# A change to a kernel

A Trainium2 kernel in Tile. Each change is traced through the code before it is run; then its result is given, and at the end why.

## The inputs

From the reference program:

~~~python
D_MODEL = 2048
BATCH = 1
SEQ = 256
DEPTH = 2
DEC_BATCH = 8
DEC_SEQ = 8
PAST_LEN = 2048
PAGE_SIZE = 128
A_HEADS = 8
A_HEAD_DIM = D_MODEL // 16
A_WIDTH = A_HEADS * A_HEAD_DIM
MOBA_BLOCK = 256
MOBA_TOPK = 3
MOBA_Q_CHUNK = 32
REL_BUCKETS = 32
REL_MAX_DIST = 128
B_HEADS = 4
B_HEAD_DIM = D_MODEL // 8
B_WIDTH = B_HEADS * B_HEAD_DIM
MLSTM_CHUNK = 64
C_WIDTH = D_MODEL
CONV_K = 3
N_EVEN = (DEPTH + 1) // 2
N_ODD = DEPTH // 2
EVEN_SPLITS = (A_WIDTH,) * 4 + (B_WIDTH,) * 5 + (B_HEADS, B_HEADS)
EVEN_IN = sum(EVEN_SPLITS)
EVEN_MIX = A_WIDTH + B_WIDTH
ODD_IN = 4 * C_WIDTH
ALPHA = (2.0 * DEPTH) ** 0.25
BETA = (8.0 * DEPTH) ** -0.25
LN_EPS = 1e-5
kernel_name = 'moba_mlstm_shortconv_deepnorm_step'
~~~

The reference program's inputs, by name, type and shape:

~~~text
x_prompt: float32 [1, 256, 2048]
x_sample: float32 [8, 8, 2048]
cache_k: float32 [1, 160, 128, 8, 128]
cache_v: float32 [1, 160, 128, 8, 128]
page_table: int32 [8, 16]
state_C: float32 [1, 8, 4, 256, 256]
state_n: float32 [1, 8, 4, 256]
state_m: float32 [1, 8, 4]
state_conv: float32 [1, 8, 2, 2048]
w_in_even: float32 [1, 2048, 9224]
w_out_even: float32 [1, 2048, 2048]
mlstm_gate_bias: float32 [1, 8]
mlstm_norm_g: float32 [1, 1024]
rel_bias: float32 [8, 32]
w_in_odd: float32 [1, 2048, 8192]
w_out_odd: float32 [1, 2048, 2048]
conv_w: float32 [1, 3, 2048]
ln_g: float32 [2, 2048]
ln_b: float32 [2, 2048]
~~~

## The kernel

This version passes the check below. Parts that the changes do not touch are left out, as marked.

~~~python
import math
from contextlib import ExitStack
import concourse.bass as bass
import concourse.tile as tile
from concourse import mybir
from concourse._compat import with_exitstack
F32 = mybir.dt.float32
F32R = mybir.dt.float32r
I32 = mybir.dt.int32
AF = mybir.ActivationFunctionType
OP = mybir.AluOpType
AX = mybir.AxisListType
# ... lines 13 to 15 left out
T = 256
NB = 8
NS = 8
N = T + NB * NS
KT = D // 128
AH = 8
BH = 4
DK = 256
NPG = 16
NPOOL = 160
NEG = -1e30
ALPHA = (2.0 * 2) ** 0.25
EPS = 1e-5
SCALE = 128 ** -0.5
EVEN_TILES = 73
N_TILES = EVEN_TILES + 16 + 64 + 16
C_ID, C_CM, C_SM, C_LT, C_OB, C_END = 0, 128, 256, 320, 384, 392
S_LG, S_LB, S_NG, S_CW, S_GB, S_M0, S_REL, S_HIST, S_END = 0, 32, 64, 72, 120, 122, 130, 138, 394
HOLD = "hold"
# ... lines 35 to 38 left out
BETWEEN = 4
SLACK = 0.1
LATE = 3.5
def _rev(ap, first, n):
    return bass.AP(tensor=ap.tensor, offset=ap.offset + first, ap=[list(ap.ap[0]), [-1, n]])
def _free(ap, off, dims):
    return bass.AP(tensor=ap.tensor, offset=ap.offset + off, ap=[list(ap.ap[0])] + [list(d) for d in dims])
class Plan:
    def __init__(self):
        self.pe = self.act = self.dve = self.dma = self.t = 0.0
    def spend(self, engine, cost):
        self.t = max(getattr(self, engine), self.t) + cost
        setattr(self, engine, self.t)
        self.t += 0.1
# ... lines 53 to 58 left out
class Metered:
    def __init__(self, plan, engine, obj, fixed, rate):
        self.__dict__.update(plan=plan, engine=engine, obj=obj, cost=(fixed, rate))
    def __getattr__(self, name):
        return self.plan.metered(self.engine, getattr(self.obj, name), *self.cost)
class Chain:
    def __init__(self, plan):
        self.plan = plan
        self.queue = []
        self.urgent = []
        self.done = set()
        self.names = set()
        self.held = False
        self.t = 0.0
    def add(self, name, gen):
        self.names.add(name)
        self.queue.append((name, gen, self.plan.t))
    def add_urgent(self, name, gen):
        self.urgent.append((name, gen, self.plan.t))
    def step(self, paced=False):
        while self.queue or self.urgent:
# ... lines 80 to 84 left out
            if paced and (t > self.plan.pe + SLACK or self.plan.dve > self.plan.pe + LATE):
                return False
            self.plan.t = t
            try:
                self.held = next(gen) is HOLD
                self.t = self.plan.t
                return True
            except StopIteration:
                self.t = self.plan.t
                self.held = False
                self.done.add(name)
                self.queue.pop(0)
        return False
    def until(self, name):
        while name not in self.done:
            assert self.queue or self.urgent, name
            self.step()
    def flush(self):
        while self.step():
            pass
@with_exitstack
def trunk_kernel(ctx, tc, x_in, kc, vc, pages, cst_in, seg_in, hot_in, small_in, c0_in, n0_in, w_in,
                 y_out, k_out, v_out, cp_out, cs_out, n_out, m_out, conv_out):
    nc = tc.nc
# ... lines 109 to 116 stand in the diff
        plan.spend("pe", 0.11)
        plan.t -= 0.1
        nc.tensor.transpose(out, in_, identity)
    ctx.enter_context(tc.manual_schedule())
    pc = ctx.enter_context(tc.tile_pool(name="pc", bufs=1))
    px = ctx.enter_context(tc.tile_pool(name="px", bufs=1))
    st = ctx.enter_context(tc.tile_pool(name="st", bufs=1))
    ps = ctx.enter_context(tc.tile_pool(name="ps", bufs=1, space=PSUM))
    dr = ctx.enter_context(tc.tile_pool(name="dr", bufs=1, space=DRAM))
    def bank(tag, bufs, shape=(128, 512)):
        return ps.tile(list(shape), F32, name=tag, tag=tag, bufs=bufs)
    lin_bank = lambda: bank("lin", 2)
    kv_bank = lambda: bank("kv", 3)
    a_bank = lambda: bank("mA", 1)
    b_bank = lambda: bank("mB", 1)
    c_bank = lambda: bank("mC", 1)
    cst = pc.tile([128, C_END], F32, name="cst")
    small = pc.tile([128, S_END], F32, name="small")
    pt = pc.tile([1, NB * NPG], I32, name="pt")
    eps = pc.tile([128, 1], F32, name="eps")
    ones = pc.tile([128, 128], F32, name="ones")
    ident = cst[:, C_ID:C_ID + 128]
    cmask = cst[:, C_CM:C_CM + 128]
    smask = cst[:, C_SM:C_SM + 64]
    ltri = cst[:, C_LT:C_LT + 64].rearrange("p (i j) -> p i j", i=8)
    onb = cst[:, C_OB:C_OB + 8]
    Xh = px.tile([128, KT, N], F32R, name="Xh")
    Xl = px.tile([128, KT, N], F32R, name="Xl")
    M = px.tile([128, KT, N], F32, name="M")
    def split(h, l, src):
        act(h, src, AF.Copy)
        dve.tensor_tensor(l, src, h.bitcast(F32), op=OP.subtract)
    items = []
    podd = {}
    LIN = "lin"
    class Lin:
        def __init__(self, ct, post, tag=LIN, x=None, n=N):
            self.ct, self.post, self.tag, self.x, self.n, self.ps = ct, post, tag, x or even_x, n, None
# ... lines 155 to 161 stand in the diff
            self.split = split
    def lin_load(ct, half):
# ... lines 164 to 175 stand in the diff
                kt = half * 8 + k
                c = slice(k * 128, k * 128 + 128)
                xh, xl = lt.x(kt)
                mm(o, lhsT=h[:, c], rhs=xh, start=kt == 0, stop=False)
                mm(o, lhsT=h[:, c], rhs=xl, start=False, stop=False)
                mm(o, lhsT=l[:, c], rhs=xh, start=False, stop=kt == KT - 1)
                if k == 3:
                    between()
        return f
    def lin_items(lt):
        return [Item(lin_load(lt.ct, half), lin_pe(lt, half), (lambda lt=lt: lt.post(lt.ps[:, :lt.n])) if half else None)
                for half in range(2)]
    def group_items(lts, step):
        out = []
        for half in range(2):
            its = [Item(lin_load(lt.ct, half), None, (lambda lt=lt: lt.post(lt.ps[:, :N])) if half else None)
                   for lt in lts]
            def pe(hls, between, half=half):
                if half == 0:
                    for lt in lts:
                        lt.ps = lin_bank() if lt.tag == LIN else kv_bank()
                for k0 in range(0, 8, step):
                    for lt, (h, l) in zip(lts, hls):
                        for k in range(k0, k0 + step):
                            kt = half * 8 + k
                            c = slice(k * 128, k * 128 + 128)
                            o = lt.ps[:, :N]
                            xh, xl = lt.x(kt)
                            mm(o, lhsT=h[:, c], rhs=xh, start=kt == 0, stop=False)
                            mm(o, lhsT=h[:, c], rhs=xl, start=False, stop=False)
                            mm(o, lhsT=l[:, c], rhs=xh, start=False, stop=kt == KT - 1)
# ... lines 207 to 210 left out
    A, B, C = Chain(plan), Chain(plan), Chain(plan)
    nc.scalar.preload_act_table_set("natural_log_exp_and_others")
    dve.memset(ones, 1.0 / D)
    dve.memset(eps, EPS)
    warm = b_bank()
    for _ in range(13):
        mm(warm[:, :128], lhsT=ones, rhs=ones, start=True, stop=True)
    def x_load(a, b):
        nc.sync.dma_start(M[:, a:b, :], x_in[:, a:b, :])
# ... lines 220 to 231 stand in the diff
    kT = p1_.tile([128, AH, N], F32, name="kT")
    vp = p1_.tile([128, 2, AH, 128], F32, name="vp")
    early = pa_.tile([128, 2048 + 128], F32, name="S", tag="S", bufs=2)
    hot = early[:32, 0:1024]
    rel = dr.tile([8, 512], F32, name="rel")
    def bias_rows():
        r = b_bank()
        mm(r[:8, :512], lhsT=small[:32, S_REL:S_REL + 8], rhs=hot[:, :512], start=True, stop=True)
        yield HOLD
# ... lines 241 to 249 stand in the diff
            act(qT[:, h, :], p[:, :T], AF.Copy)
            dve.tensor_copy(qs[:, h, :], p[:, T:])
        return f
    k_seen = [0]
# ... lines 254 to 261 stand in the diff
    def post_v(h):
        def f(p):
            if h >= 2:
                B.until(f"v{h - 2}")
            v = p1_.tile([128, N], F32, name="vstage", tag="vstage", bufs=2)
            act(v, p, AF.Copy)
            nc.gpsimd.dma_start(v_out[h], v)
            B.add(f"v{h}", v_natural(h, v))
        return f
    def v_natural(h, v):
        yield
        t = b_bank()
        transpose(t[:, 0:128], v[:, 0:128], ident)
        transpose(t[:, 128:256], v[:, 128:256], ident)
        transpose(t[:64, 256:384], v[:, 256:320], ident)
# ... lines 277 to 285 stand in the diff
        act(out, out, AF.Exp, scale=-1.0)
        act(out, out, AF.Ln, bias=1.0)
        yield
        dve.scalar_tensor_tensor(out, p, 0.0, out, op0=OP.min, op1=OP.subtract)
        yield
        act(out if last is None else last, out, AF.Exp)
        yield
    def gate_tile():
        return podd["p"].tile([128, N], F32, name="sg", tag="sg", bufs=2) if podd else pa_.tile([128, N], F32, name="sg", tag="sg")
    def post_ga(h):
        def g(p):
            sg = gate_tile()
            yield from sigmoid(p, sg)
            dve.tensor_tensor(M[:, h, :], p, sg, op=OP.mult)
            B.add(f"attn{h}", prompt_head(h))
        return lambda p: C.add(f"post{cga[h]}", g(p))
    def prompt_head(h):
        bt = p1_.tile([128, 256], F32, name="bt", tag="bt", bufs=2)
        nc.gpsimd.dma_start(bt, bass.AP(tensor=rel.tensor, offset=rel.offset + 512 * h, ap=[[1, 128], [1, 256]]))
        s = b_bank()
        mm(s[:, 0:128], lhsT=qT[:, h, 0:128], rhs=kT[:, h, 0:128], start=True, stop=True)
        mm(s[:, 128:384], lhsT=qT[:, h, 128:256], rhs=kT[:, h, 0:256], start=True, stop=True)
        yield HOLD
        S = p1_.tile([128, 384], F32, name="pS", tag="pS")
        st4 = p1_.tile([128, 8], F32, name="st4", tag="st4", bufs=2)
        dve.scalar_tensor_tensor(S[:, 0:128], s[:, 0:128], SCALE, _rev(bt, 127, 128), op0=OP.mult, op1=OP.add)
        dve.scalar_tensor_tensor(S[:, 128:384], s[:, 128:384], SCALE, _rev(bt, 255, 256), op0=OP.mult, op1=OP.add)
        dve.tensor_reduce(st4[:, 0:1], S[:, 0:128], axis=AX.X, op=OP.max, negate=True)
        dve.tensor_reduce(st4[:, 1:2], S[:, 128:384], axis=AX.X, op=OP.max, negate=True)
        yield
        act(S[:, 0:128], S[:, 0:128], AF.Exp, bias=st4[:, 0:1], accum_out=st4[:, 2:3])
        act(S[:, 128:384], S[:, 128:384], AF.Exp, bias=st4[:, 1:2], accum_out=st4[:, 3:4])
        yield
        dve.reciprocal(st4[:, 4:6], st4[:, 2:4])
        dve.tensor_scalar(S[:, 0:128], S[:, 0:128], st4[:, 4:5], None, op0=OP.mult)
        dve.tensor_scalar(S[:, 128:384], S[:, 128:384], st4[:, 5:6], None, op0=OP.mult)
        yield
        t = b_bank()
        for j in range(3):
            transpose(t[:, j * 128:j * 128 + 128], S[:, j * 128:j * 128 + 128], ident)
        yield HOLD
        P = p1_.tile([128, 384], F32, name="pP", tag="pP")
        act(P, t[:, :384], AF.Copy)
        yield
        o = b_bank()
        mm(o[:, 0:256], lhsT=vp[:, 0, h, :], rhs=P[:, 0:256], start=True, stop=False, skip_group_check=True)
        mm(o[:, 128:256], lhsT=vp[:, 1, h, :], rhs=P[:, 256:384], start=False, stop=True, skip_group_check=True)
# ... lines 333 to 431 stand in the diff
        wi = w.rearrange("p (i j) -> p i j", i=8)
        wi2 = w2.rearrange("p (i j) -> p i j", i=8)
        gj = G[:, None, :].to_broadcast([128, 8, 8])
        gi = G[:, :, None].to_broadcast([128, 8, 8])
        dve.tensor_tensor(wi, gj, gi, op=OP.is_gt)
        dve.tensor_tensor(wi2, gj, gi, op=OP.is_equal)
        dve.tensor_tensor(wi2, wi2, ltri, op=OP.mult)
        dve.tensor_tensor(w, w, w2, op=OP.add)
        dve.tensor_reduce(r[:, 0:8], wi, axis=AX.X, op=OP.add)
        dve.tensor_scalar(r[:, 8:16], r[:, 0:8], 2.5, NEG, op0=OP.is_ge, op1=OP.mult)
        yield
        dve.tensor_reduce(r[:, 16:20], S[:, :1024].rearrange("p (n k) -> p n k", n=4), axis=AX.X, op=OP.max)
        yield
        dve.tensor_reduce(r[:, 20:24], S[:, 1024:2048].rearrange("p (n k) -> p n k", n=4), axis=AX.X, op=OP.max)
        yield
        dve.tensor_reduce(r[:, 24:25], S[:, 2048:2112], axis=AX.X, op=OP.max)
        dve.tensor_tensor(r[:, 16:24], r[:, 16:24], r[:, 8:16], op=OP.add)
        dve.tensor_reduce(r[:, 25:26], r[:, 16:25], axis=AX.X, op=OP.max, negate=True)
        dve.tensor_scalar(r[:, 32:40], r[:, 8:16], r[:, 25:26], None, op0=OP.add)
        yield
        for n in range(8):
            act(S[:, n * 256:n * 256 + 256], S[:, n * 256:n * 256 + 256], AF.Exp, bias=r[:, 32 + n:33 + n],
                accum_out=r[:, 40 + n:41 + n])
            if n % 2:
                yield
# ... lines 457 to 553 stand in the diff
    written = {}
    qm, km = {}, {}
    def open_mlstm():
        B.flush()
        p1.__exit__(None, None, None)
        ml.pool = tc.tile_pool(name="p2", bufs=1)
        ml.p = ml.pool.__enter__()
        ml.ST = ml.p.tile([128, 448], F32, name="dt", tag="dt")[:, 0:N]
        ml.seg = ml.p.tile([128, 3, DK], F32, name="hn", tag="hn").rearrange("p j d -> p (j d)")[0:4, 0:2 * N]
        ml.n0 = ml.p.tile([128, BH, 2, NB], F32, name="n0")
# ... lines 564 to 571 left out
        ml.ks = ml.p.tile([128, DK], F32R, name="kws")
        ml.vs = ml.p.tile([128, 2, DK], F32R, name="vms")
# ... lines 574 to 576 left out
        ml.on = ml.p.tile([128, 8], F32R, name="on")
        act(ml.on, onb, AF.Copy)
# ... lines 579 to 581 left out
    def post_gate(p):
        P2 = ml.p
        g6 = M[:, 10:16, :]
# ... lines 585 to 587 left out
        act(gi, p[0:4], AF.Identity, bias=small[0:4, S_GB:S_GB + 1])
        act(gf, p[32:36], AF.Identity, bias=small[0:4, S_GB + 1:S_GB + 2])
        dve.scalar_tensor_tensor(t, gf, -1.0, gf, op0=OP.mult, op1=OP.max)
        yield
        act(t, t, AF.Exp, scale=-1.0)
        act(t, t, AF.Ln, bias=1.0)
        yield
        dve.scalar_tensor_tensor(lf, gf, 0.0, t, op0=OP.min, op1=OP.subtract)
        dve.tensor_tensor_scan(bb, ml.seg[:, 0:N], lf, 0.0, op0=OP.mult, op1=OP.add)
        a = ml.ST[0:4, :]
        dve.tensor_tensor(a, gi, bb, op=OP.subtract)
# ... lines 599 to 601 left out
        s8 = lambda ap, o: _free(ap, T + o, [[8, 8]])
        dve.tensor_tensor(s8(am, 0), s8(a, 0), m0, op=OP.max)
        dve.tensor_tensor_scan(Mx, ml.seg[:, N:2 * N], am, NEG, op0=OP.add, op1=OP.max)
# ... lines 605 to 695 left out
    def mlstm_head(hd):
# ... lines 697 to 753 left out
        for j, (c, n) in enumerate(TOK):
# ... lines 755 to 761 left out
            else:
                mm(o, lhsT=dt[:64, 384:448], rhs=vn[:64, 2, :257], start=True, stop=False, skip_group_check=True)
                for kt in range(2):
                    mm(t[:64, 256:257], lhsT=ml.qn[:, kt, :], rhs=vn[:, 0, 256:257], start=False, stop=False,
                       skip_group_check=True)
# ... lines 767 to 797 left out
        act(rs, var, AF.Ln, bias=eps)
        act(rs, rs, AF.Exp, scale=-0.5)
# ... lines 800 to 903 left out
        act(y, var, AF.Ln, bias=eps)
        act(y, y, AF.Exp, scale=-0.5)
# ... lines 906 to 919 left out
        its[0].before = fn
# ... lines 921 to 925 left out
    ct = 0
# ... lines 927 to 931 left out
    cq, ck, cv, cga = take(8), take(8), take(8), take(8)
# ... lines 933 to 938 left out
    def first_load(raw):
        begun.append(raw)
        if len(begun) == 3:
            for kind, a, b in START:
                if kind == "x":
                    x_load(a, b)
                else:
                    c = slice(512 * b, 512 * b + 512)
                    nc.sync.dma_start(begun[a][:, c], w_in[cq[a], 0][:, c])
    def first_split(h, l, raw):
        begun.append((h, l, raw))
        if len(begun) == 6:
            for kind, a, b in START:
                if kind == "x":
                    x_split(a, b)
                else:
                    c = slice(512 * b, 512 * b + 512)
                    split(*(t[:, c] for t in begun[3 + a]))
    def load_8(raw, load=lin_load(cq[0], 1)):
        x_load(8, 12)
        load(raw)
    def load_12(raw, load=lin_load(cq[2], 1)):
        load(raw)
        x_load(12, 16)
        for t, src in ((small, small_in), (pt, pages), (hot, hot_in), (cst, cst_in)):
            nc.sync.dma_start(t, src)
    items += group_items(first[:3], 4)
    for it in items[:3]:
        it.load, it.split = first_load, first_split
    items[3].load, items[3].split = load_8, lambda *t: (x_split(8, 12), split(*t))
    items[5].load, items[5].split = load_12, lambda *t: (split(*t), x_split(12, 16))
    for lt in first[3:]:
        items += lin_items(lt)
    lh = []
    for h, c in enumerate(ck):
        lh += lin_items(Lin(c, post_k(h)))
    for h in range(AH):
        lh += lin_items(Lin(cv[h], post_v(h)))
        lh += lin_items(Lin(cga[h], post_ga(h)))
    def first_gate(p):
        open_mlstm()
        C.add(f"post{g_ct}", post_gate(p))
    g_ct = take(1)[0]
    lh += lin_items(Lin(g_ct, first_gate))
    for step in MLSTM_ORDER:
        for n, c in enumerate(take(6 if step[0] == "h" else 4)):
            i = int(step[1])
            if step[0] == "h":
                lh += lin_items(Lin(c, (post_qm, post_km, post_vm)[n // 2](i, n % 2)))
# ... lines 988 to 1000 stand in the diff
    used = 2
    free = len(lh) - TAIL
    head, n_head = HEAD
# ... lines 1004 to 1017 stand in the diff
        items += lh[used:max(goal, used)]
# ... lines 1019 to 1025 stand in the diff
    items[-1].pre = last_half
    def to_out_even():
        for n in (8, 10, 12):
            split_x(n, n + 2)
            C.step()
        C.flush()
        split_x(14, 16)
        ml.pool.__exit__(None, None, None)
        pa.__exit__(None, None, None)
        g = tc.tile_pool(name="po", bufs=1)
# ... lines 1036 to 1044 left out
        act(X2["eye"], ident, AF.Copy)
        act(X2["minus"], ones, AF.Copy, scale=-1.0)
        for ft in range(4):
            residual_load(ft)
        for i, o in enumerate((S_LG, S_LB)):
            split(X2["h"][:, :, N + i], X2["l"][:, :, N + i], small[:, o:o + KT])
    X2 = {}
    class Late:
        def tile(self, *a, **k):
            return podd["p"].tile(*a, **k)
    late = Late()
    xr = {}
    def residual_load(ft):
        if ft < KT:
            xr[ft] = late.tile([128, N], F32, name="xr", tag="xr", bufs=5)
            nc.gpsimd.dma_start(xr[ft], x_in[:, ft, :])
    make = ln_tile(0, late, residual_load, lambda ft: xr[ft])
    lts = [Lin(c, make(ft), "kv") for ft, c in enumerate(take(16))]
    its = []
    for lt in lts:
        its += lin_items(lt)
    items += mark_before(its, to_out_even)
    def ln_even():
        yield from ln_finish(late)
        nc.scalar.preload_act_table_set("silu_and_others")
        B.done.add("stats")
    def to_odd():
        B.add("ln", ln_even())
# ... lines 1073 to 1091 left out
    def post_xin(ft):
        def f(p):
# ... lines 1094 to 1098 left out
            dve.scalar_tensor_tensor(U[:, 2:258], t[:, :T], a, c[:, :T], op0=OP.subtract, op1=OP.mult)
            dve.scalar_tensor_tensor(_free(U, 260, [[10, 8], [1, 8]]), s3(t[:, T:]), a, s3(c[:, T:]),
                                     op0=OP.subtract, op1=OP.mult)
            w = lambda k: small[:, S_CW + 16 * k + ft:S_CW + 16 * k + ft + 1]
            y = late.tile([128, 336], F32, name="yc", tag="yc", bufs=2)
            act(y, U[:, 0:336], AF.Identity, scale=w(0))
# ... lines 1105 to 1107 left out
            act(ncv[:, ft, 0:2], U[:, 256:258], AF.Copy)
            act(ncv[:, ft, 2:18].rearrange("p (b k) -> p b k", b=8), _free(U, 266, [[10, 8], [1, 2]]), AF.Copy)
# ... lines 1110 to 1113 left out
    def post_g(ft):
        def f(p):
# ... lines 1116 to 1118 left out
            act(sg, t, AF.Silu, scale=-1.0, bias=a)
            dve.scalar_tensor_tensor(sg[:, :T], sg[:, :T], -1.0, y[:, :T], op0=OP.mult, op1=OP.mult)
            dve.scalar_tensor_tensor(s3(sg[:, T:]), s3(sg[:, T:]), -1.0, _free(y, 258, [[10, 8], [1, 8]]),
# ... lines 1122 to 1124 left out
    def post_b(ft):
        def f(p):
            sg = odd.pop(("m", ft))
            t, a = normed(p)
            dve.scalar_tensor_tensor(sg, t, a, sg, op0=OP.subtract, op1=OP.mult)
            split(Xh[:, ft, :], Xl[:, ft, :], sg)
            ln_norm(ft, ln.mean, ln.y)
            ln_affine(0, ft, M[:, ft, :])
        return f
    lts = []
    for ft in range(KT):
        for kind in (post_c, post_xin, post_g, post_b):
            lts.append(Lin(take(1)[0], kind(ft), "kv", x=odd_x, n=N + 2))
    its = []
    for lt in lts:
        its += lin_items(lt)
    items += mark_before(its, to_odd)
    make = ln_tile(1, late, lambda ft: None, lambda ft: M[:, ft, :])
    for ft, c in enumerate(take(16)):
        its = lin_items(Lin(c, make(ft), "kv"))
        if ft == 0:
            its[0].before = B.flush
        if ft == KT - 1:
# ... lines 1148 to 1179 stand in the diff
        C.step(True)
        B.step(True)
        A.step(True)
    def posts():
        nonlocal pending
        again = []
        for f, t in pending:
            plan.t = t
            f = f()
            if callable(f):
                again.append((f, plan.t))
        pending = again
    ahead(HL)
    i = 0
    while i < len(items):
        it = items[i]
        g = it.group
        if it.before:
            posts()
            posts()
            plan.t = plan.pe
            it.before()
        if it.pre:
            plan.t = plan.pe
            it.pre()
        while n_split < i + g:
            ahead(i + g)
        plan.t = max(ready[i + n] for n in range(g))
        if g > 1:
# ... lines 1209 to 1222 stand in the diff
        f()
    finish = ln_finish(late)
    next(finish)
    total, sh, sl = (late.tile([128, N], t, name=n, tag=n) for n, t in (("lst", F32), ("lsh", F32R), ("lsl", F32R)))
    dve.tensor_tensor(total, ln.s[:, 0, :], M[:, KT - 1, :], op=OP.add)
    split(sh, sl, total)
    for _ in finish:
        pass
    split(X2["h"][:, KT - 1, :N], X2["l"][:, KT - 1, :N], M[:, KT - 1, :])
    banks = [kv_bank, kv_bank, kv_bank, lin_bank, lin_bank, c_bank, a_bank, b_bank]
    for ft in range(KT):
        t = banks[ft % 8]()[:, :N]
        mm(t, lhsT=X2["eye"], rhs=X2["h"][:, ft, :N], start=True, stop=False)
        mm(t, lhsT=X2["eye"], rhs=X2["l"][:, ft, :N], start=False, stop=False)
        mm(t, lhsT=X2["minus"], rhs=sh, start=False, stop=False)
        mm(t, lhsT=X2["minus"], rhs=sl, start=False, stop=True)
        o = M[:, ft, :]
# ... lines 1240 to 1244 left out
        else:
            act(o, o, AF.Identity, scale=g, bias=b)
        nc.sync.dma_start(y_out[ft], o)
    podd["g"].__exit__(None, None, None)
def _bucket(d):
# ... lines 1250 to 1252 left out
    large = 16 + (np.log(nf / np.float32(16)) / np.float32(math.log(128 / 16)) * np.float32(16)).astype(np.int32)
    return np.where(n < 16, n, np.minimum(large, 31))
def _constants():
# ... lines 1256 to 1259 left out
    cst[:, C_CM:C_CM + 128] = np.where(i[:, None] <= i[None, :], 0.0, NEG)
    j = np.arange(64)
    ok = (j[:, None] // 8 == j[None, :] // 8) & (j[:, None] <= j[None, :])
    cst[:64, C_SM:C_SM + 64] = np.where(ok, 0.0, NEG)
# ... lines 1264 to 1270 left out
    hot[:, 512:] = np.where(d < 0, NEG, 0.0)
# ... lines 1272 to 1277 left out
def _tiles(w, cols, rows=range(KT)):
# ... lines 1279 to 1283 left out
def kernel(x_prompt, x_sample, cache_k, cache_v, page_table, state_C, state_n, state_m, state_conv,
# ... lines 1285 to 1292 left out
    kc = np.ascontiguousarray(
        np.asarray(cache_k)[0].reshape(NPOOL, 128, 2, 4, 128).transpose(0, 2, 4, 3, 1).reshape(NPOOL, 2, 128, 512))
    vc = np.ascontiguousarray(np.asarray(cache_v)[0].reshape(NPOOL, 128, 1024))
# ... lines 1296 to 1353 left out
~~~

## The check

Each version is built for the chip and then run in the instruction-level simulator with its race detector on. The run must end, and the outputs must be finite and agree with the reference within bounds. A version can fail by a data race, a semaphore race, a deadlock, NaN or inf, wrong values, a read of memory that it has not written, or a refusal by the build. The simulator fills memory that was never written with NaN and refuses most reads of bytes that still belong to an earlier tile. Tile gives a tile its slot at its first write; tiles of one tag take their slots in the order in which the code first writes them, while other ready work may be reordered; a deadlock over slots is found when the kernel is built. The race detector takes semaphore waits and drains, with what follows from them, as order. Queue order serves between TensorE's matmuls and transposes, except in the row-tile case below; on another engine it does not order a compute instruction's write after an earlier compute instruction's read, whatever the distance. It also counts as data races, when nothing orders them, two engines on one PSUM bank and 32-partition quadrant, reads included; two matmuls from different row tiles of one tiling mode into one bank and quadrant; and two Pool instructions in which different Q7 cores both read or both write the same 16 partitions, the cores being counted from each operand's start partition. A wait on an engine's compute instruction covers its earlier compute instructions. Most reads of SBUF or PSUM bytes last written under another tensor's name are refused, padding included.

## Change 1, to the kernel above

~~~diff
--- before.py
+++ after.py
@@ -109,8 +109,8 @@
     plan = Plan()
     act = plan.metered("act", nc.scalar.activation, 0.07, 0.00086)
     dve = Metered(plan, "dve", nc.vector, 0.06, 0.00105)
-    def mm(out, lhsT, rhs, **k):
-        plan.spend("pe", math.prod(rhs.shape[1:]) * (4 if rhs.dtype == F32 else 1) / 2400)
+    def mm(out, lhsT, rhs, passes=4, **k):
+        plan.spend("pe", math.prod(rhs.shape[1:]) * (passes if rhs.dtype == F32 else 1) / 2400)
         plan.t -= 0.1
         nc.tensor.matmul(out, lhsT=lhsT, rhs=rhs, **k)
     def transpose(out, in_, identity):
@@ -155,7 +155,7 @@
     def even_x(kt):
         return Xh[:, kt, :], Xl[:, kt, :]
     class Item:
-        def __init__(self, load, pe, post=None, before=None, pre=None):
+        def __init__(self, load, pe, post=None, before=None, pre=None, split=split):
             self.load, self.pe, self.post = load, pe, post
             self.before, self.pre = before, pre
             self.group = 1
@@ -164,12 +164,15 @@
         def f(raw):
             nc.sync.dma_start(raw, w_in[ct, half])
         return f
+    in_banks = []
     def lin_pe(lt, half):
         def f(hl, between):
             h, l = hl
             if half == 0:
-                if f"post{lt.ct - 2}" in C.names:
-                    C.until(f"post{lt.ct - 2}")
+                if lt.tag == LIN:
+                    if len(in_banks) > 1 and f"post{in_banks[-2]}" in C.names:
+                        C.until(f"post{in_banks[-2]}")
+                    in_banks.append(lt.ct)
                 lt.ps = lin_bank() if lt.tag == LIN else kv_bank()
             o = lt.ps[:, :lt.n]
             for k in range(8):
@@ -220,12 +223,13 @@
     pa = tc.tile_pool(name="pa", bufs=1)
     pa_ = pa.__enter__()
     qs = pa_.tile([128, AH, 64], F32, name="qs")
-    ks = pa_.tile([128, AH, 2, 64], F32R, name="ks")
-    vs = pa_.tile([128, AH * 128], F32R, name="vs")
-    qpad = [pa_.tile([128, AH, 128], F32R, name=f"qpad{i}") for i in range(2)]
-    dt15 = pa_.tile([128, 136], F32, name="dt15")
-    for q in qpad:
-        nc.gpsimd.memset(q.bitcast(F32), 0.0)
+    ks = pa_.tile([128, AH, 64], F32, name="ks")
+    vs = pa_.tile([64, AH * 128], F32, name="vs")
+    qp = pa_.tile([128, AH, 4, 32], F32, name="qp")
+    dt15 = pa_.tile([128, 2, 136], F32, name="dt15")
+    om = pa_.tile([128, 12], F32, name="om")
+    nc.gpsimd.memset(qp, 0.0)
+    nc.gpsimd.memset(om, NEG)
     p1 = tc.tile_pool(name="p1", bufs=1)
     p1_ = p1.__enter__()
     qT = M[:, 8:16, 0:T]
@@ -241,9 +245,13 @@
         row = early[:8, 1024:1536]
         dve.tensor_tensor(row, r[:8, :512], hot[:8, 512:1024], op=OP.add)
         nc.gpsimd.dma_start(rel, row)
-        for b2 in range(2):
-            nc.gpsimd.dma_start(dt15[64 * b2:64 * b2 + 64],
-                                bass.AP(tensor=rel.tensor, offset=rel.offset + 120, ap=[[512, 8], [1, 8], [1, 136]]))
+        for hf in range(2):
+            for j in range(4):
+                nc.gpsimd.dma_start(dt15[32 * j:32 * j + 32, hf, :],
+                                    bass.AP(tensor=rel.tensor, offset=rel.offset + 512 * (4 * hf + j) + 120,
+                                            ap=[[0, 4], [1, 8], [1, 136]]))
+        dve.tensor_tensor(om[:, 4:8], onb[:, 0:4], onb[:, 4:8], op=OP.add)
+        dve.tensor_scalar(om[:, 4:8], om[:, 4:8], 1.0, -NEG, op0=OP.subtract, op1=OP.mult)
         yield
     def post_q(h):
         def f(p):
@@ -254,8 +262,7 @@
     def post_k(h):
         def f(p):
             act(kT[:, h, :], p, AF.Copy)
-            act(ks[:, h, 0, :], p[:, T:], AF.Copy)
-            dve.tensor_tensor(ks[:, h, 1, :], p[:, T:], ks[:, h, 0, :].bitcast(F32), op=OP.subtract)
+            dve.tensor_copy(ks[:, h, :], p[:, T:])
             nc.gpsimd.dma_start(k_out[h], kT[:, h, :])
             k_seen[0] += 1
         return f
@@ -277,9 +284,7 @@
         yield HOLD
         c = slice(h * 128, h * 128 + 128)
         act(vp[:, :, h, :], t[:, :256].rearrange("p (j d) -> p j d", j=2), AF.Copy)
-        act(vs[:64, c], t[:64, 256:384], AF.Copy)
-        yield HOLD
-        dve.tensor_tensor(vs[64:128, c], t[:64, 256:384], vs[:64, c].bitcast(F32), op=OP.subtract)
+        dve.tensor_copy(vs[:, c], t[:64, 256:384])
         yield
     def sigmoid(p, out, last=None):
         act(out, p, AF.Abs)
@@ -333,99 +338,77 @@
         yield HOLD
         dve.tensor_tensor(M[:, h, 0:T], o[:, 0:256], M[:, h, 0:T], op=OP.mult)
         yield
-    class Pair:
-        pass
-    pairs = [Pair() for _ in range(NB // 2)]
+    class Unit:
+        def __init__(self, n):
+            self.n, self.quad, self.half = n, n // 2, n % 2
+            self.kps, self.PT = {}, {}
+    units = [Unit(n) for n in range(4)]
+    pv_groups = [0]
     def page(b, j):
         return nc.sync.value_load(pt[0:1, b * NPG + j:b * NPG + j + 1], min_val=0, max_val=NPOOL - 1)
-    k_page = {}
-    def k_load(b, blk, half):
+    def k_load(u, blk, b4):
         def f(raw):
             r = raw.rearrange("p (g f) -> p g f", g=2)
-            if half == 0:
-                k_page[b, blk] = [page(b, 2 * blk + j) for j in range(2)]
-            for j, n in enumerate(k_page[b, blk]):
-                nc.sync.dma_start(r[:, j, :], kc[bass.ds(n, 1), half].rearrange("o p f -> (o p) f"))
+            for j in range(2):
+                n = page(4 * u.quad + b4, 2 * blk + j)
+                nc.sync.dma_start(r[:, j, :], kc[bass.ds(n, 1), u.half].rearrange("o p f -> (o p) f"))
         return f
-    def v_load(b, j):
+    def v_load(u, b4, pp):
         def f(raw):
-            nc.sync.dma_start(raw, vc[bass.ds(page(b, j), 1)].rearrange("o p f -> (o p) f"))
+            r = raw.rearrange("p (g f) -> p g f", g=2)
+            for j in range(2):
+                n = page(4 * u.quad + b4, 2 * pp + j)
+                nc.sync.dma_start(r[:, j, :], vc[bass.ds(n, 1), :, 512 * u.half:512 * u.half + 512]
+                                  .rearrange("o p f -> (o p) f"))
         return f
-    def k_start(p):
-        pr = pairs[p]
-        if p:
-            A.until(f"own{p - 1}")
-        for b2 in range(2):
-            b = 2 * p + b2
-            src = qs[:, :, 8 * b:8 * b + 8]
-            hi = _free(qpad[b2], 64 * b2, [[136, 8], [1, 8]])
-            lo = _free(qpad[b2], 64 * (1 - b2), [[136, 8], [1, 8]])
-            act(hi, src, AF.Copy)
-            dve.tensor_tensor(lo, src, hi.bitcast(F32), op=OP.subtract)
-    def k_own(p):
-        pr = pairs[p]
+    def k_start(quad):
+        for b in range(4):
+            c = 8 * b
+            src = qs[:, :, 32 * quad + c:32 * quad + c + 8]
+            if b % 2:
+                act(qp[:, :, b, c:c + 8], src, AF.Copy)
+            else:
+                dve.tensor_copy(qp[:, :, b, c:c + 8], src)
+    def k_own(u):
         o = a_bank()
-        for b2 in range(2):
-            b = 2 * p + b2
-            for h in range(AH):
-                mm(o[:, 16 * b2:16 * b2 + 16], lhsT=qpad[b2][:, h, :], rhs=ks[:, h, :, 8 * b:8 * b + 8],
-                   start=h == 0, stop=h == 7)
-        yield HOLD
-        t = pa_.tile([128, 32], F32, name="town", tag="town")
-        for b2 in range(2):
-            b = 2 * p + b2
-            hi, lo = slice(64 * b2, 64 * b2 + 64), slice(64 - 64 * b2, 128 - 64 * b2)
-            act(t[hi, 0:16], o[lo, 16 * b2:16 * b2 + 16], AF.Copy, scale=SCALE)
-        yield HOLD
-        for b2 in range(2):
-            b = 2 * p + b2
-            hi = slice(64 * b2, 64 * b2 + 64)
-            c = slice(2048 + 8 * b, 2056 + 8 * b)
-            dve.scalar_tensor_tensor(t[hi, 16:32], o[hi, 16 * b2:16 * b2 + 16], SCALE, t[hi, 0:16],
-                                     op0=OP.mult, op1=OP.add)
-            dve.tensor_tensor(t[hi, 0:8], t[hi, 16:24], t[hi, 24:32], op=OP.add)
-            dve.tensor_tensor(pr.S[hi, c], t[hi, 0:8], _rev(dt15[hi], 7, 8), op=OP.add)
-        yield
-    def k_item(p, b2, blk, half):
-        b = 2 * p + b2
-        pr = pairs[p]
-        def pe(hl, between):
-            if half == 0:
-                pr.kps[b2, blk] = kv_bank()
-            kps = pr.kps[b2, blk]
+        for j in range(4):
+            h = 4 * u.half + j
+            mm(o[32 * j:32 * j + 32, :64], lhsT=qs[:, h, 32 * u.quad:32 * u.quad + 32], rhs=ks[:, h, :], passes=2,
+               start=True, stop=True)
+        yield HOLD
+        w = u.S[:, 2048:2112].rearrange("p (b k) -> p b k", b=8)
+        d = dt15[:, u.half, :]
+        bias = bass.AP(tensor=d.tensor, offset=d.offset + 7, ap=[list(d.ap[0]), [0, 8], [-1, 8]])
+        dve.scalar_tensor_tensor(w, o[:, :64].rearrange("p (b k) -> p b k", b=8), SCALE, bias, op0=OP.mult, op1=OP.add)
+        m = om[:, 4 - 4 * u.quad:12 - 4 * u.quad]
+        dve.tensor_tensor(w, w, m[:, :, None].to_broadcast([128, 8, 8]), op=OP.add)
+        yield
+    def k_item(u, blk, b4):
+        def pe(raw, between):
+            if b4 == 0:
+                u.kps[blk] = kv_bank()
+            o = u.kps[blk]
+            v = raw.rearrange("p (g h k) -> p g h k", g=2, h=4)
             for j in range(4):
-                h = 4 * half + j
-                for n, part in enumerate(hl):
-                    v = part.rearrange("p (g h k) -> p g h k", g=2, h=4)[:, :, j, :]
-                    mm(kps[:, :256], lhsT=qpad[b2][:, h, :], rhs=v, start=half + j + n == 0,
-                       stop=half == 1 and j == 3 and n == 1)
+                mm(o[32 * j:32 * j + 32, :256], lhsT=qp[:, 4 * u.half + j, b4, :], rhs=v[:, :, j, :],
+                   passes=2, start=b4 == 0, stop=b4 == 3)
         def post():
-            kps = pr.kps[b2, blk]
-            hi, lo = slice(64 * b2, 64 * b2 + 64), slice(64 - 64 * b2, 128 - 64 * b2)
-            t = pa_.tile([128, 256], F32, name="tk", tag="tk", bufs=2)
-            act(t[hi], kps[lo, :256], AF.Copy, scale=SCALE)
-            def add():
-                dve.scalar_tensor_tensor(
-                    pr.S[hi, blk * 256:blk * 256 + 256], kps[hi, :256], SCALE, t[hi],
-                    op0=OP.mult, op1=OP.add, accum_out=pr.G[hi, blk:blk + 1])
-                if b2 == 1 and blk == 7:
-                    start_softmax(p)
-            return add
+            act(u.S[:, blk * 256:blk * 256 + 256], u.kps.pop(blk)[:, :256], AF.Identity, scale=SCALE,
+                accum_out=u.G[:, blk:blk + 1])
+            if blk == 7:
+                A.add(f"softmax{u.n}", softmax(u))
         def pre():
-            if (b2, blk, half) == (0, 0, 0):
-                pr.S = pa_.tile([128, 2048 + 128], F32, name="S", tag="S", bufs=2)
-                pr.G = pa_.tile([128, 8], F32, name="G", tag="G", bufs=2)
-                dve.memset(pr.S[:, 2048:2112], NEG)
-            if (p, b2, blk, half) == (0, 1, 6, 0) or p and (b2, blk, half) == (0, 0, 0):
+            if (blk, b4) == (0, 0):
+                u.S = pa_.tile([128, 2048 + 128], F32, name="S", tag="S", bufs=2)
+                u.G = pa_.tile([128, 8], F32, name="G", tag="G", bufs=2)
+            if (u.n, blk, b4) == (0, 7, 0) or u.n and (blk, b4) == (0, 0):
                 assert k_seen[0] == AH
-                A.add_urgent(f"own{p}", k_own(p))
-        return Item(k_load(b, blk, half), pe, post if half else None, pre=pre)
-    def start_softmax(p):
-        A.add(f"softmax{p}", softmax(p))
-    def softmax(p):
-        pr = pairs[p]
-        S, G = pr.S, pr.G
-        dve.tensor_tensor(S[:, 1920:2048], S[:, 1920:2048], _rev(dt15, 135, 128), op=OP.add)
+                A.add_urgent(f"own{u.n}", k_own(u))
+        return Item(k_load(u, blk, b4), pe, post if b4 == 3 else None, pre=pre, split=False)
+    def softmax(u):
+        S, G = u.S, u.G
+        d = dt15[:, u.half, :]
+        dve.tensor_tensor(S[:, 1920:2048], S[:, 1920:2048], _rev(d, 135, 128), op=OP.add)
         w = pa_.tile([128, 64], F32, name="w", tag="w")
         w2 = pa_.tile([128, 64], F32, name="w2", tag="w2")
         r = pa_.tile([128, 64], F32, name="r", tag="r")
@@ -457,97 +440,79 @@
         act(S[:, 2048:2112], S[:, 2048:2112], AF.Exp, bias=r[:, 25:26], accum_out=r[:, 48:49])
         yield
         dve.tensor_reduce(r[:, 49:50], r[:, 40:49], axis=AX.X, op=OP.add)
-        dve.reciprocal(r[:, 50:51], r[:, 49:50])
-        dve.tensor_copy(S[:, 2112:2176], S[:, 2048:2112])
-        pr.rinv = pa_.tile([128, 2], F32, name="rinv", tag="rinv", bufs=2)
-        for b2 in range(2):
-            for o in (0, 64):
-                dve.tensor_copy(pr.rinv[o:o + 64, b2:b2 + 1], r[64 * b2:64 * b2 + 64, 50:51])
-        yield
-        for b2 in range(2):
-            for g in range(4):
-                yield from p_group(p, b2, g)
-            t = a_bank()
-            c = slice(64 * b2, 64 * b2 + 64)
-            transpose(t[:, :64], S[c, 2048:2176], ident[c, c])
-            yield HOLD
-            PO = pa_.tile([128, 128], F32R, name="PO", tag="PO", bufs=2)
-            act(PO[:, 0:64], t[:, :64], AF.Copy)
-            yield HOLD
-            dve.tensor_tensor(PO[:, 64:128], t[:, :64], PO[:, 0:64].bitcast(F32), op=OP.subtract)
-            pr.PT[b2, 4] = PO
-            A.done.add(f"pt{p}.{b2}.4")
-            yield
-    def p_group(p, b2, g):
-        pr = pairs[p]
-        while 4 * b2 + g >= pr.pv_done + 3:
+        u.rinv = pa_.tile([128, 2], F32, name="rinv", tag="rinv", bufs=2)
+        dve.reciprocal(u.rinv[:, 0:1], r[:, 49:50])
+        dve.tensor_scalar(S[:, 2048:2112], S[:, 2048:2112], u.rinv[:, 0:1], None, op0=OP.mult)
+        yield
+        for g in range(4):
+            yield from p_group(u, g)
+        t = a_bank()
+        transpose(t[:64, :128], S[:, 2048:2112], ident)
+        yield HOLD
+        u.PO = pa_.tile([64, 128], F32, name="PO", tag="PO", bufs=2)
+        act(u.PO, t[:64, :128], AF.Copy)
+        A.done.add(f"po{u.n}")
+        yield
+    def p_group(u, g):
+        while 4 * u.n + g >= pv_groups[0] + 3:
             yield
         t = a_bank()
-        rows = slice(64 * b2, 64 * b2 + 64)
         for j in range(4):
             c = (4 * g + j) * 128
-            transpose(t[:, j * 64:j * 64 + 64], pr.S[rows, c:c + 128], ident[rows, rows])
-        yield HOLD
-        PT = pa_.tile([128, 4, 128], F32R, name="PT", tag="PT", bufs=3)
-        tv = t[:, :256].rearrange("p (j c) -> p j c", c=64)
-        act(PT[:, :, 0:64], tv, AF.Copy)
-        yield HOLD
-        dve.tensor_tensor(PT[:, :, 64:128], tv, PT[:, :, 0:64].bitcast(F32), op=OP.subtract)
-        pr.PT[b2, g] = PT
-        A.done.add(f"pt{p}.{b2}.{g}")
-        yield
-    def v_item(p, g, b2, j):
-        b = 2 * p + b2
-        pg = 4 * g + j
-        pr = pairs[p]
+            transpose(t[:, j * 128:j * 128 + 128], u.S[:, c:c + 128], ident)
+        yield HOLD
+        PT = pa_.tile([128, 4, 128], F32, name="PT", tag="PT", bufs=3)
+        act(PT, t.rearrange("p (j c) -> p j c", c=128), AF.Copy)
+        u.PT[g] = PT
+        A.done.add(f"pt{u.n}.{g}")
+        yield
+    def v_item(u, g, b4, pp):
         def pre():
-            if pg == 15 and p + b2 == 0:
-                C.until(f"post{cga[-1]}")
-                B.until("v7")
-            if pg == 0:
-                pr.v[b2] = [kv_bank() for _ in range(2)]
-            if j == 0:
-                A.until(f"pt{p}.{b2}.{g}")
-            if pg == 15:
-                A.until(f"pt{p}.{b2}.4")
-        def pe(hl, between):
-            w = pr.PT[b2, g][:, j, :]
-            for hf in range(2):
-                for n, part in enumerate(hl):
-                    mm(pr.v[b2][hf], lhsT=w, rhs=part[:, hf * 512:hf * 512 + 512], start=pg == 0 and n == 0, stop=False)
-            if pg == 15:
-                for hf in range(2):
-                    mm(pr.v[b2][hf], lhsT=pr.PT[b2, 4], rhs=vs[:, hf * 512:hf * 512 + 512], start=False, stop=True)
-            if j == 3:
-                pr.pv_done += 1
+            if (g, b4, pp) == (0, 0, 0):
+                u.v = kv_bank()
+            if (b4, pp) == (0, 0):
+                A.until(f"pt{u.n}.{g}")
+            if (g, b4, pp) == (3, 3, 1):
+                if u.n == 0:
+                    C.until(f"post{cga[-1]}")
+                    B.until("v7")
+                A.until(f"po{u.n}")
+        def pe(raw, between):
+            r = raw.rearrange("p (g f) -> p g f", g=2)
+            for n in range(2):
+                for j in range(4):
+                    mm(u.v[32 * j:32 * j + 32, 128 * b4:128 * b4 + 128],
+                       lhsT=u.PT[g][:, 2 * pp + n, 32 * j:32 * j + 32], rhs=r[:, n, 128 * j:128 * j + 128], passes=2,
+                       start=g == b4 == pp == n == 0, stop=g == 3 and pp == n == 1, skip_group_check=True)
+            if b4 == 3 and pp == 1:
+                pv_groups[0] += 1
         def post():
-            if pg == 15:
-                v_evac(p, b2)
-        return Item(v_load(b, pg), pe, post, pre=pre)
-    def v_evac(p, b2):
-        b = 2 * p + b2
-        pr = pairs[p]
-        if b:
-            A.until(f"out{b - 1}")
-        O = pa_.tile([128, AH * 128], F32, name="O", tag="O")
-        for hf in range(2):
-            act(O[:, hf * 512:hf * 512 + 512], pr.v[b2][hf], AF.Identity, scale=pr.rinv[:, b2:b2 + 1])
-        A.add_urgent(f"out{b}", v_out_task(b, O))
-    def v_out_task(b, O):
-        yield
-        for hf in range(2):
-            t = a_bank()
-            for j in range(4):
-                c = (4 * hf + j) * 128
-                transpose(t[:, j * 128:j * 128 + 128], O[:, c:c + 128], ident)
-            yield HOLD
-            u = pa_.tile([128, 4, 8], F32, name="u", tag="u", bufs=2)
-            act(u, _free(t, 64 + 32 * hf, [[136, 4], [1, 8]]), AF.Copy)
-            yield HOLD
-            dve.tensor_tensor(u, _free(t, 32 * hf, [[136, 4], [1, 8]]), u, op=OP.add)
-            m = M[:, 4 * hf:4 * hf + 4, T + 8 * b:T + 8 * b + 8]
-            dve.tensor_tensor(m, m, u, op=OP.mult)
-            yield
+            if u.n:
+                A.until(f"out{u.n - 1}")
+            O = pa_.tile([128, 4, 128], F32, name="O", tag="O")
+            act(O, u.v.rearrange("p (b d) -> p b d", b=4), AF.Identity, scale=u.rinv[:, 0:1])
+            A.add_urgent(f"out{u.n}", v_out_task(u, O))
+        return Item(v_load(u, b4, 2 * g + pp), pe, post if (g, b4, pp) == (3, 3, 1) else None, pre=pre, split=False)
+    def v_out_task(u, O):
+        yield
+        t = a_bank()
+        for j in range(4):
+            h = 4 * u.half + j
+            mm(t[:, 32 * j:32 * j + 32], lhsT=vs[:, h * 128:h * 128 + 128], rhs=u.PO[:, 32 * j:32 * j + 32],
+               start=True, stop=True)
+        yield HOLD
+        own = pa_.tile([128, 4, 32], F32, name="u", tag="u")
+        act(own, t[:, :128].rearrange("p (j c) -> p j c", j=4), AF.Copy)
+        yield
+        t = a_bank()
+        for b in range(4):
+            transpose(t[:, b * 128:b * 128 + 128], O[:, b, :], ident)
+        yield HOLD
+        o4 = own.rearrange("p j (b q) -> p j b q", b=4)
+        dve.tensor_tensor(o4, _free(t, 0, [[32, 4], [136, 4], [1, 8]]), o4, op=OP.add)
+        m = M[:, 4 * u.half:4 * u.half + 4, T + 32 * u.quad:T + 32 * u.quad + 32]
+        dve.tensor_tensor(m, m, own, op=OP.mult)
+        yield
     class ML:
         pass
     ml = ML()
@@ -988,13 +953,10 @@
             else:
                 lh += lin_items(Lin(c, (post_om, post_gm)[n % 2](2 * i + n // 2, c)))
     assert ct == EVEN_TILES
-    for pr in pairs:
-        pr.PT, pr.kps, pr.v = {}, {}, {}
-        pr.pv_done = 0
     segs = {}
-    for p in range(NB // 2):
-        segs["K", p] = [k_item(p, b2, blk, half) for b2 in range(2) for blk in range(8) for half in range(2)]
-        segs["V", p] = [v_item(p, g, b2, j) for b2 in range(2) for g in range(4) for j in range(4)]
+    for u in units:
+        segs["K", u.n] = [k_item(u, blk, b4) for blk in range(8) for b4 in range(4)]
+        segs["V", u.n] = [v_item(u, g, b4, pp) for g in range(4) for b4 in range(4) for pp in range(2)]
     order = [it for s in ("K0", "K1", "V0", "K2", "V1", "K3", "V2", "V3") for it in segs[s[0], int(s[1])]]
     lh[1].pre = lambda: (posts(), k_start(0), B.add("bias", bias_rows()))
     items += lh[:2]
@@ -1004,14 +966,13 @@
     for n, it in enumerate(order):
         if n == 32:
             items += lh[used:used + BETWEEN]
-            items[-BETWEEN].pre = lambda: k_start(1)
             used += BETWEEN
-        if n in (80, 144, 208, 224, 240) and items[-1].post is order[n - 1].post and used < len(lh):
+        if n in (80, 144, 208, 240) and items[-1].post is order[n - 1].post and used < len(lh):
             items.append(lh[used])
             used += 1
-        if n in (88, 152):
+        if n == 92:
             old = it.pre
-            it.pre = lambda old=old, p=n // 64 + 1: (old(), k_start(p))
+            it.pre = lambda old=old: (old(), k_start(1))
         items.append(it)
         done = n + 1
         goal = head * done // n_head if done < n_head else head + (free - head) * (done - n_head) // (len(order) - n_head)
@@ -1019,7 +980,7 @@
         used = max(goal, used)
     items += lh[used:]
     def last_half():
-        A.until(f"out{NB - 1}")
+        A.until("out3")
         B.flush()
         C.flush()
         split_x(0, 8)
@@ -1148,32 +1109,38 @@
             its[0].before = lambda: nc.scalar.preload_act_table_set("natural_log_exp_and_others")
         items += its
     assert ct == N_TILES
-    RAW, HL = 5, 5
-    n_load = n_split = 0
-    pe_done = 0
+    RAW, HL, AHEAD = 9, 4, 14
+    n_load = n_split = splits = used_up = 0
     raws, hls = {}, {}
-    loaded, ready, ended = {}, {}, {}
+    loaded, ready, freed, ended = {}, {}, {}, {}
     pending = []
     def ahead(limit):
-        nonlocal n_load, n_split
+        nonlocal n_load, n_split, splits
         while True:
             moved = False
-            if n_load < len(items) and n_load < n_split + RAW:
+            if n_load < len(items) and (n_load < RAW or n_load - RAW in freed):
                 raws[n_load] = st.tile([128, 1024], F32, name="raw", tag="raw", bufs=RAW)
                 items[n_load].load(raws[n_load])
-                plan.dma = max(plan.dma, ready.get(n_load - RAW, 0.0) + 2.0) + 1.5
+                plan.dma = max(plan.dma, freed.get(n_load - RAW, 0.0) + 2.0) + 1.5
                 loaded[n_load] = plan.dma + 0.9
                 n_load += 1
                 moved = True
-            elif n_split < min(len(items), limit) and n_split < pe_done + HL and n_split < n_load:
-                h = st.tile([128, 1024], F32R, name="sh", tag="sh", bufs=HL)
-                l = st.tile([128, 1024], F32R, name="sl", tag="sl", bufs=HL)
-                plan.t = max(loaded[n_split], ended.get(n_split - HL, 0.0))
-                items[n_split].split(h, l, raws.pop(n_split))
-                ready[n_split] = plan.t
-                hls[n_split] = (h, l)
-                n_split += 1
-                moved = True
+            elif n_split < n_load and n_split < limit:
+                if not items[n_split].split:
+                    hls[n_split] = raws.pop(n_split)
+                    ready[n_split] = loaded[n_split]
+                    n_split += 1
+                    moved = True
+                elif splits < used_up + HL:
+                    h = st.tile([128, 1024], F32R, name="sh", tag="sh", bufs=HL)
+                    l = st.tile([128, 1024], F32R, name="sl", tag="sl", bufs=HL)
+                    plan.t = max(loaded[n_split], ended.get(splits - HL, 0.0))
+                    items[n_split].split(h, l, raws.pop(n_split))
+                    ready[n_split] = freed[n_split] = plan.t
+                    hls[n_split] = (h, l)
+                    n_split += 1
+                    splits += 1
+                    moved = True
             if not moved:
                 return
     def stages():
@@ -1209,14 +1176,17 @@
             it.pe([hls.pop(i + n) for n in range(g)], stages)
         else:
             it.pe(hls.pop(i), stages)
-        pe_done = i
-        for n in range(g):
-            ended[i + n] = plan.pe
         end = plan.pe
         stages()
         posts()
-        ahead(i + HL)
-        pe_done = i + g
+        if it.split:
+            for n in range(g):
+                ended[used_up + n] = end
+            ahead(i + AHEAD)
+            used_up += g
+        else:
+            freed[i] = end
+            ahead(i + AHEAD)
         pending += [(items[i + n].post, end) for n in range(g) if items[i + n].post]
         i += g
     for f, t in pending:
~~~

### Trace

1. The hunks, in the diff's order.
   - `mm` gains `passes`, used only in `plan.spend`.
   - `Item` takes `split`.
   - `lin_pe` waits through the new list `in_banks`.
   - The pa tiles change: `ks` [128,8,64], `vs` [64,1024], `qp` [128,8,4,32], `dt15` [128,2,136], `om` [128,12].
   - `bias_rows` loads `dt15` with eight DMAs and fills `om[:, 4:8]`.
   - `post_k` and `v_natural` copy fp32 into `ks` and `vs`.
   - `Pair` becomes `Unit` (four heads by four sequences). K, own, softmax, V and output are rewritten on the tags kv, mA, S, G, PT, PO, rinv, O and u.
   - The item order and the place of `k_start(1)` change.
   - `last_half` waits for `out3`.
   - The loader has RAW 9, HL 4, AHEAD 14 and the dicts `freed` and `ended`.

2. `split=split` as a default: the class body of `Item` assigns no name `split`, so the default is the kernel's function. K and V items pass False. `passes` has its own parameter, so it never reaches `nc.tensor.matmul`.

3. Does `in_banks` protect both lin banks? For the third LIN tile through `lin_pe`, `in_banks[-2]` is the tile two back, whose bank is reused. Its post ran while the tile one back took two items, so its name is already in `C.names`. Kv-tagged tiles lose the wait on `post{ct-2}`. The printed adds of such names to C are `post_ga` and `post_gate`, both LIN, and `to_out_even` calls `C.flush()` first. The bodies of `ln_tile` and the mLSTM posts are left out, so nothing rests on them.

4. `v_natural`: ScalarE reads `t[:, :256]` and VectorE then reads `t[:64, 256:384]` in one bank, with the yield between them gone. Is that a bank conflict? HOLD only steers the Python chain. Both reads are on one tile, and Tile serializes two engines on one bank within a tensor. Closed. `vs` rows 0..63 are all written, under that name.

5. `dt15`: row 32j+8b+q, half hf, column c holds `rel[512*(4hf+j)+120+q+c]`. The source shape is 4 by 8 by 136 and the destination is 32 by 136, 4352 elements each. The own bias reads column 7-k, hence rel index 127+q-k, the same one that `prompt_head` uses. The last page starts at column 135, index 255+q, distance 128+q. Both match the removed code.

6. `om`: gpsimd sets twelve columns to NEG and `bias_rows` overwrites 4..7 with (onb[b]+onb[b+4]-1)*1e30. Quad 0 reads columns 4..11, quad 1 reads 0..7, so the four foreign sequences get NEG. The rows need onb[b]+onb[b+4] to be 1 where (p//8)%4 == b. That holds if `onb` repeats every 64 rows, but the constants' lines are left out. `ml.on` copies all 128 rows of it, which fits but does not prove it. This stays a residual risk. Two NEGs add to -2e30, which is finite.

7. `k_item`, blk 0: b4=0 calls `kv_bank()`. Four matmuls write quadrants 0, 32, 64 and 96, columns 0..255, with start; b4=1..3 accumulate. The Trainium skill on PSUM says `first_mm` clears the bank only in the quadrants written, so the four starts do not disturb each other. All use 128 rows, so only column tiles differ, and those may share a bank. `qp[:, h, b4, :]` is nonzero only at 8*b4..8*b4+7, so row 8b+q sums only sequence b. The K view (g h k) with j gives [128,2,128], 256 columns. Last trip: blk 7 writes S columns 1792..2047 and the post adds the softmax.

8. `k_start(1)` overwrites the same diagonal blocks of `qp`, so the zeros survive. It is called at order index 92, inside V0 (64..95). K0 and K1 (0..63) use quad 0, and K2 starts at 96. Readers precede it and users follow it.

9. Own scores: `own0` is added at index 28 of K0 as before, the softmax at 31. `own{n}` for n>0 is added at the first item of K_n. The output bank quadrants 0..3, columns 0..63, are all written before VectorE reads. S columns 2048..2111 need no memset now, since the first VectorE write covers all of them.

10. S slots: two, one first taken by `early`. S1 takes that slot in K1, after `bias_rows`, which was queued at `lh[1].pre`. S2 is first written in K2. V0's last item waited for `po0`, and that is set after the final transpose reads S0. S3 after V1 is alike. G follows.

11. PT has three slots. Unit 0 group 3 yields while 3 >= pv_groups+3, so it needs group 0 consumed; V0 reaches `A.until("pt0.3")` with pv_groups = 3. Unit 1 group 3 needs 7 < pv+3, and pv is 7 then. Unit 3 group 3 needs 15 < 15+3. No endless loop. PO and rinv have two slots: unit 2's PO needs pv >= 9, after `out0` was forced at V1's end. Unit 2's rinv is written after K2, when V0's evacuation has been emitted.

12. `v_item`: start is true only for g=b4=pp=n=0, once per quadrant. It clears the whole bank there, so the first matmul of b4=1..3 finds clear bits and overwrites, the idiom the Trainium skill on PSUM gives for groups on disjoint columns. Pages: load index 2g+pp gives 4g+2pp+j, and PT slot 2pp+n matches. At g=3, b4=3, pp=1 all 512 columns of all quadrants are written before `act(O, ...)`.

13. Output: `O[:, b, :]` transposed puts row 32j+8b+q at column 128b+32j+8b+q, that is 32j+136b+q, exactly the `_free` dims. Own part: K=64 with `vs` and `PO`, four starts in disjoint columns, no accumulation. The later 128-row transposes reuse mA after `act(own, ...)` has read it. `PO` carries 1/sum through the scaled S, and O gets it through scale. VectorE has one PSUM input and one SBUF input. M is [128,4,32] on both sides.

14. Scheduling insertion: `items[-1].post is order[n - 1].post` now compares None with None at V items. At worst one more `lh` item is inserted, still in sequence. Harmless.

15. Loader: raw n waits until n-9 is in `freed`. Split items are freed at their split, others after `it.pe`. At item i, `splits` may reach `used_up+4`; the group of three needs 3, so `while n_split < i + g` ends. The first `ahead(4)` loads nine raws, so `first_load` reaches its third call, and index 5 loads `pt` before the first page at index 18. `ahead` runs before `used_up += g`, as the old `pe_done` did. No slot wait precedes its release in program order.

16. Space per partition: st goes from 61440 to 69632 bytes, +8192. pa loses 2048 (ks), 4096 (qpad), 2048 (tk), 2048 (O) and 128 (town), and gains 544 (dt15), 48 (om) and 256 (u): about -9520. During pa the total falls. The po pool sits beside the larger st, and its tiles are mostly left out, so no total forms. A second residual risk.

17. Nothing found fails. The riskiest new access is the shared bank of `u.v`, closed by the single start per quadrant. The left-out `onb` layout and the po total remain as doubts. The forecast is a pass.

Verdict before the run: it passes the check (chance of passing: 75 in 100).

### Result

The version passed the check. It also gave the right result on a Trainium2 chip.

## Why change 1 passed

A near version deadlocked:

~~~text
DeadlockException: Deadlock detected!
Tile lin_3073 (needed by I-3074, InstMatmult from kernel.py::115) is waiting for a slot of tag 'lin' (without tag= or offset=, a tile's tag is its name) of pool 'ps' (bufs=2); all of that tag's slots are held by lin_2470, lin_2904.
Tile sh_3134 (needed by I-3136, InstActivation from kernel.py::57) is waiting for a slot of tag 'sh' (without tag= or offset=, a tile's tag is its name) of pool 'st' (bufs=4); all of that tag's slots are held by sh_2839, sh_2899, sh_2985, sh_3021.
[cut]
~~~

From that version to this one:

~~~diff
--- before.py
+++ after.py
@@ -126,6 +126,5 @@
     def bank(tag, bufs, shape=(128, 512)):
         return ps.tile(list(shape), F32, name=tag, tag=tag, bufs=bufs)
-    def lin_bank():
-        t = bank("lin", 2); print("   linbank", t.tensor.name if hasattr(t,"tensor") else t); return t
+    lin_bank = lambda: bank("lin", 2)
     kv_bank = lambda: bank("kv", 3)
     a_bank = lambda: bank("mA", 1)
@@ -166,10 +165,13 @@
             nc.sync.dma_start(raw, w_in[ct, half])
         return f
+    in_banks = []
     def lin_pe(lt, half):
         def f(hl, between):
             h, l = hl
             if half == 0:
-                if f"post{lt.ct - 2}" in C.names:
-                    C.until(f"post{lt.ct - 2}")
+                if lt.tag == LIN:
+                    if len(in_banks) > 1 and f"post{in_banks[-2]}" in C.names:
+                        C.until(f"post{in_banks[-2]}")
+                    in_banks.append(lt.ct)
                 lt.ps = lin_bank() if lt.tag == LIN else kv_bank()
             o = lt.ps[:, :lt.n]
@@ -1158,5 +1160,4 @@
     i = 0
     while i < len(items):
-        print("item", i, "lin" if items[i].split else "kv", nc.next_id() if hasattr(nc,"next_id") else "", "n_load", n_load, "n_split", n_split, splits, used_up)
         it = items[i]
         g = it.group
~~~

The easiest place to break is the reuse of a `lin` bank, of which there are two. In `lh`, `cv[h]` and `cga[h]` alternate, so the tile two allocations before `cga[h+1]` is `cga[h]`. The old test `post{lt.ct - 2}` counts in weight order and names `cga[h-1]`. The readers of `cga[h]`'s bank come from the generator that `post_ga` adds to chain C, which may still be unfinished when the next matmul is written. PE order then puts that matmul ahead of later PE work, and its bank is freed only by readers written after it.

The near version still had that test. The build reports `lin_3073`, needed by a matmul, waiting while `lin_2470` and `lin_2904` hold both slots, with the `sh` tiles stuck behind. The message does not name tiles by head; that one holder is a gate tile is likely. The message gives the rule: no free slot of the tag and no release that can run.

Here `in_banks` records the order in which `lin_pe` takes `lin` banks (`group_items` does not append to it), and `C.until(f"post{in_banks[-2]}")` writes all the readers first. The other differing lines only print. The kernel before change 1 had the `ct - 2` wait too; there the pacing of chain C probably finished the post in time (not run separately).

The trace in hindsight. The forecast was right. Step 3 decided it: it saw that the tile two back owns the bank and that its name is already in `C.names`. It did not see that the old `ct - 2` wait names another tile, and the last step ranked `u.v` as riskiest instead. Step 15 is false in "The first `ahead(4)` loads nine raws": nine come first, then each of four splits puts its index in `freed` and admits one more load, thirteen in that call; `first_load` still reaches its third call. Its last sentence, "No slot wait precedes its release in program order", is false too: the first two `first_split` calls only append to `begun`, yet `freed` is set after each, so raws 9 and 10 are loaded in the code before the splits that read raws 0 and 1. Those splits are ScalarE and VectorE work whose own inputs were loaded earlier in the sync queue, so nothing locks. The first page "at index 18" rests on the left-out `first`. Step 6's `onb` layout and step 16's `po` total rested on left-out lines; the pass settles both for this version.

To carry over. When a change alters the pace or order in which items are written, check that each hand-made wait before a rotating PSUM bank names the tile that last took that bank in allocation order, not one at a fixed distance in weight numbering.
